# A change to a kernel

A Trainium2 kernel in raw Bass. Each change is traced through the code before it is run; then its result is given, and at the end why.

## The inputs

From the reference program:

~~~python
D_MODEL = 1024
BATCH = 1
SEQ = 512
DEPTH = 2
N_MIXERS = 2
N_CONV_LAYERS = (DEPTH + 1) // 2
N_ATTN_LAYERS = DEPTH // 2
CONV_WIDTH = 3
N_HEADS = 16
HEAD_DIM = D_MODEL // N_HEADS
GRID_W = 64
WIN_H_MAX = 8
WIN_W = 16
D_FF = 4 * D_MODEL
NORM_EPS = 1e-6
kernel_name = "hybrid_shortconv_natten2d_encoder"
_drawn_inputs = setup_inputs
def setup_inputs(seed: int = 0) -> dict:
    key = jax.random.key(seed)
    ks = jax.random.split(key, 16)
    d = D_MODEL
    f32 = jnp.float32
    nrm = lambda k, shp, s: jax.random.normal(k, shp, f32) * s
    return {
        "x": nrm(ks[0], (BATCH, SEQ, d), 1.0),
        "norm_mix": 1.0 + nrm(ks[1], (DEPTH, d), 0.05),
        "conv_w_in": nrm(ks[2], (N_CONV_LAYERS, d, 3 * d), d ** -0.5),
        "conv_w": nrm(ks[3], (N_CONV_LAYERS, CONV_WIDTH, d), CONV_WIDTH ** -0.5),
        "conv_w_out": nrm(ks[4], (N_CONV_LAYERS, d, d), d ** -0.5),
        "attn_w_qkv": nrm(ks[5], (N_ATTN_LAYERS, d, 3 * d), d ** -0.5),
        "attn_rpb": nrm(ks[6], (N_ATTN_LAYERS, N_HEADS, 2 * WIN_H_MAX - 1, 2 * WIN_W - 1), 0.5),
        "attn_w_o": nrm(ks[7], (N_ATTN_LAYERS, d, d), d ** -0.5),
        "norm_mlp": 1.0 + nrm(ks[8], (DEPTH, d), 0.05),
        "mlp_w_up": nrm(ks[9], (DEPTH, d, D_FF), d ** -0.5),
        "mlp_w_down": nrm(ks[10], (DEPTH, D_FF, d), D_FF ** -0.5),
        "norm_final": 1.0 + nrm(ks[11], (d,), 0.05),
    }
def setup_inputs(seed=0):
    import zlib
    import numpy as np
    out = dict(_drawn_inputs(seed))
    spreads = {}
    factors = {}
    for name, (base, spread) in spreads.items():
        noise = np.random.default_rng([zlib.crc32(name.encode()), seed]).standard_normal(out[name].shape)
        drawn = base * np.exp(spread * noise) if base else spread * noise
        out[name] = __import__('jax').numpy.asarray(drawn.astype(out[name].dtype))
    for name, factor in factors.items():
        out[name] = (out[name] * factor).astype(out[name].dtype)
    return out
~~~

## The kernel

This version passes the check below. Parts that the changes do not touch are left out, as marked.

~~~python
import concourse.bass as bass
from concourse import mybir
from contextlib import ExitStack
P = 128
D = 1024
SEQ = 512
KT = D // P
HEADS = 16
HD = D // HEADS
ROWS, GW, WIN = 8, 64, 16
CHUNKS = 4
EPS = 1e-6
W_CV = 0
W_B = 16
W_OUT = 24
W_MLP0 = 38
W_V = W_MLP0 + 22 * CHUNKS
W_QK = W_V + 8
W_WO = W_QK + 16
W_MLP1 = W_WO + 8
W_END = W_MLP1 + 22 * CHUNKS
SLOTS = 4
X_SLOTS = 4
NORMAL = ("P1", "P2", "P6", "P5", "P7", "P3", "P4")
LAST = ("P1", "P2", "P5", "P6", "P3", "P7", "P4")
N_SECOND = 1 + 2 * CHUNKS
ENDS = (0, CHUNKS, 2 * CHUNKS)
STARTS = (0, 1, CHUNKS + 1)
FIRST_BANK = {"P1": 0, "P6": 0, "P7": 0, "P4": 0, "P5": 2, "P3": 2, "P2": 4}
X_SLOT_OF = {"P1": 0, "P2": 1, "P6": 2, "P5": 3}
TARGET = {"P1": (0, 0), "P2": (0, 0), "P6": (0, 1), "P5": (1, 1), "P7": (1, 1), "P3": (0, 1), "P4": (1, 0)}
KEYS = [(0, 23), (8, 31), (24, 31), (40, 24)]
HALVES = [(0, 1), (2, 3)]
CHUNKS_OF = [[(ROWS * c0, P), (ROWS * c0 + P, ROWS * nk - P)] for c0, nk in KEYS]
PROB_W = max(2 * ROWS * (KEYS[a][1] + KEYS[b][1]) for a, b in HALVES)
BIAS_W = ROWS * (23 + 31 + 24)
MASKED = -1e30
def second_first(tc):
    if tc == 0:
        return W_OUT
    return W_MLP0 + 22 * (tc - 1) + 8 if tc <= CHUNKS else W_MLP1 + 22 * (tc - 1 - CHUNKS) + 8
def up_unit(n, c, m):
    return (W_MLP0 if n == 0 else W_MLP1) + 22 * c + m
# ... lines 44 to 55 left out
UNIT_OF_RING = [w for w in range(W_END) if ring_of(w) is not None]
def order_of(tc):
    return LAST if tc in ENDS else NORMAL
# ... lines 59 to 62 left out
ADDS_WO = 16 + 12 * CHUNKS + 4
def adds_after(tc, name):
    order = order_of(tc)
    done = order[:order.index(name) + 1]
    n = sum(2 for p in done if p != "P2" or tc in ENDS) + (2 if tc in ENDS and "P7" in done else 0)
    return adds_before(tc) + n
def first_bank(tc, name):
    return 2 if name == "P4" and tc in ENDS else FIRST_BANK[name]
def x_index(tc, pos):
    return X_SLOT_OF.get(order_of(tc)[pos], pos)
def product_end(tc, pos):
    return second_first(tc) + 2 * pos + 2
def encoder(nc, x, x_tok, wave, weights, blocks, small, gains, rpb, out):
    f32, f32r = mybir.dt.float32, mybir.dt.float32r
    ALU, ACT = mybir.AluOpType, mybir.ActivationFunctionType
    ctx = ExitStack()
    with ctx:
        def sb(name, shape, dt=f32):
            return ctx.enter_context(nc.sbuf_tensor(name, shape, dt))
        def sem(name):
            return ctx.enter_context(nc.semaphore(name))
        xs = sb("xs", [P, 4, D])
        a_h = sb("a_h", [P, KT, SEQ], f32r)
        a_l = sb("a_l", [P, KT, SEQ], f32r)
# ... lines 87 to 92 left out
        gb = sb("gb", [P, D])
# ... lines 94 to 97 left out
        nrm = sb("nrm", [P, 6, 4])
# ... lines 99 to 101 left out
        def stage(k):
            return raw_all[:, 4 * P * k:4 * P * (k + 1)].rearrange("p (s n) -> p s n", s=4)
        def first_form(t, w):
            return t[:, w % SLOTS, :].rearrange("p (k n) -> p k n", k=KT)
        def second_form(t, w):
            return t[:, w % SLOTS, :].rearrange("p (k n) -> p k n", k=2)
# ... lines 108 to 110 left out
        Y = [big[:, 6144 + 2048 * q:8192 + 2048 * q] for q in range(4)]
        T1, T2 = big[:, 14336:16384], big[:, 16384:18432]
        Y11, Y12, Y21, Y22 = Y
        Y_SOURCE = {"P1": Y11, "P2": Y21, "P6": T2, "P5": T1, "P7": Y12, "P3": Y22, "P4": Y21}
# ... lines 115 to 123 left out
        xn = [big[:, 4096:5120], big[:, 5120:6144], big[:, 0:1024], big[:, 1024:2048]]
        v_tile = [big[:, 6144 + D * t:6144 + D * (t + 1)] for t in range(4)]
        v_shift = [big[:, 10240 + D * s:10240 + D * (s + 1)] for s in range(4)]
        V_AT = [(v_tile[0], v_tile[1]), (v_shift[0], v_shift[1]), (v_shift[1], v_shift[2]),
# ... lines 128 to 132 left out
        BIAS_AT = [0, 8 * 23, 8 * 23, 8 * 54]
# ... lines 134 to 138 left out
        bank = [ctx.enter_context(nc.psum_tensor(f"bank{b}", [P, 512], f32)) for b in range(8)]
        score, tposed, attn_out = bank[2:4], bank[4:6], bank[6]
        sums, spread = bank[7][:, 0:4], bank[6]
        def norm_banks(n, half):
            if n == 3:
                return [(0, 1, 2, 7), (3, 4, 5, 6)][half]
            return [(4, 5, 6, 7), (2, 3, 0, 1)][half]
        WO_BANKS = [(0, 1, 7, 2), (3, 4, 5, 6)]
        V_BANKS = [(4, 5, 6, 7), (0, 1, 2, 3)]
        def q_bank(j):
            return 0 if j else 7
        def k_bank(j):
            return 1 if j else 6
        def up_bank(n, c, m):
            if c == 0 and m < 4:
                return norm_banks(2 * n + 1, 0)[m]
            return 6 + m % 2
# ... lines 156 to 162 left out
        rows_dram = nc.dram_tensor("bias_rows", [HEADS, ROWS, 31, ROWS], f32, kind="Internal").ap()
        bias_dram = nc.dram_tensor("bias_tiles", [P, HEADS, BIAS_W], f32, kind="Internal").ap()
# ... lines 165 to 169 left out
        gb_in = sem("gb_in")
# ... lines 171 to 182 left out
        sqa_zero = sem("sqa_zero")
# ... lines 184 to 189 left out
        unit_done = sem("unit_done")
        tile_done = sem("tile_done")
# ... lines 192 to 201 left out
        a_hi = sem("a_hi")
        a_ready = sem("a_ready")
# ... lines 204 to 208 left out
        x_lo = sem("x_lo")
        adds = sem("adds")
        sq_acc = sem("sq_acc")
        xn_ready = sem("xn_ready")
        tr_done = sem("tr_done")
        out_ready = sem("out_ready")
        v_got = sem("v_got")
        v_done = sem("v_done")
# ... lines 217 to 229 left out
        def gain(n, m):
            return par[:, n * KT + m:n * KT + m + 1]
# ... lines 232 to 241 left out
                     "P5": (t_sum, 3 * tc + 1), "P6": (t_sum, 3 * tc + 2), "P7": (t_sum, 3 * tc + 3),
                     "P4": (t4_in, 16 * (tc + 1))}[name]
            return Y_SOURCE[name][:, D * u:D * (u + 1)], *there
        def x_count(tc, pos):
            return {"P1": 4, "P2": 12, "P6": 15, "P5": 16}.get(order_of(tc)[pos], 13 + pos)
        def pos_of(tc, name):
            return order_of(tc).index(name)
        block = ctx.enter_context(nc.Block())
        @block.sync
        def _(sp):
            sp.dma_start(par[:], small).then_inc(par_in, 16)
            for k in range(KT):
                sp.dma_start(xT[:, k, :], x[k]).then_inc(x_in[k], 16)
                sp.dma_start(raw_all[:, 4 * P * k:4 * P * (k + 1)], wave[k]).then_inc(first_in[k], 16)
            for r in range(4, len(UNIT_OF_RING)):
                sp.wait_ge(w_split, UNIT_OF_RING[r - 4] + 1)
                sp.dma_start(raw_all[:, D * (r % 4):D * (r % 4 + 1)], weights[r]).then_inc(raw_in[r % 4], 16)
                if r == 8:
                    sp.wait_ge(ssq_added, KT - 1)
                    for t in range(4):
                        sp.dma_start(xs[:, t, :], x_tok[t]).then_inc(xs_in, 16)
            for t in range(3):
                sp.wait_ge(out_ready, t + 1)
                sp.dma_start(out[t], xn[t]).then_inc(stored, 16)
            for f in range(2):
                sp.wait_ge(out_ready, 4 + f)
                at = slice(512 * f, 512 * f + 512)
                sp.dma_start(out[3][:, at], xn[3][:, at]).then_inc(stored, 16)
            sp.wait_ge(stored, 16 * 5)
        @block.gpsimd
        def _(pool):
            def load_block(tc, q):
                pool.dma_start(Y[q], blocks[tc, q]).then_inc(y_in[q], 16)
            def load_gain(n):
                if n > 1:
                    pool.wait_ge(xn_ready, 4 * (n - 1))
                pool.dma_start(gb[:], gains[n - 1]).then_inc(gb_in, 16)
            def add_t4(tc):
                pool.wait_ge(t_sum, 3 * tc + 2)
                pool.wait_ge(w_split, second_first(tc) + 4)
                pool.dma_start(Y21, T2, accum_op=ALU.add).then_inc(t4_in, 16)
            def reload(tc):
                order = order_of(tc)
                for q, name in (((0, "P1"), (3, "P3"), (1, "P7"), (2, "P4")) if order is LAST else
                                ((0, "P1"), (1, "P7"), (3, "P3"), (2, "P4"))):
                    pool.wait_ge(w_split, product_end(tc, order.index(name)))
                    load_block(tc + 1, q)
# ... lines 289 to 306 left out
                               ).then_inc(masked_out, 16)
            for q in (0, 1, 3, 2):
                load_block(0, q)
            load_gain(1)
            pool.wait_ge(rows_in, 16 * ROWS)
            pool.wait_ge(masked_out, 16 * KT)
            for c in range(WIN):
                for blk in (0, 1, 3):
# ... lines 315 to 318 left out
                    src = rows_dram[:, :, first:first + WIN, :].rearrange("h r c k -> r h (c k)")
                    pool.dma_start(dst, src).then_inc(tiles_in, 16)
            add_t4(0)
            reload(0)
            load_gain(2)
            for tc in range(1, CHUNKS + 1):
                add_t4(tc)
                if tc < CHUNKS:
                    reload(tc)
            load_gain(3)
            pool.wait_ge(w_split, second_first(CHUNKS) + 14)
            pool.memset(v_shift[3][HD:P, :], 0.0).then_inc(shift_zero, 1)
            for half in range(2):
# ... lines 332 to 337 left out
            pool.wait_ge(tiles_in, 16 * 3 * WIN)
            pool.wait_ge(tr_done, 16)
            for j in range(KT):
                load_bias(j)
            pool.wait_ge(pv_done, 2 * KT)
            for q in (0, 1, 3, 2):
                load_block(CHUNKS + 1, q)
            load_gain(4)
            for tc in range(CHUNKS + 1, N_SECOND):
                add_t4(tc)
                if tc < N_SECOND - 1:
                    reload(tc)
        @block.tensor
        def _(pe):
            def three(dst, sh, sl, mh, ml, start, stop, again=False):
                nc.tensor.matmul(dst, sh, mh, start=start, stop=False, skip_group_check=again)
                nc.tensor.matmul(dst, sh, ml, start=False, stop=False, skip_group_check=again)
                return nc.tensor.matmul(dst, sl, mh, start=False, stop=stop, skip_group_check=again)
            def unit(w, b, half=None, ready=None):
                wh, wl = first_form(wh_all, w), first_form(wl_all, w)
                cols = slice(0, SEQ) if half is None else slice(256 * half, 256 * half + 256)
                pe.wait_ge(w_split, w + 1)
                for k in range(KT):
                    if ready is not None:
                        pe.wait_ge(a_ready, ready + k // 2 + 1)
                    last = three(bank[b][:, cols], wh[:, k, :], wl[:, k, :], a_h[:, k, cols], a_l[:, k, cols],
                                 k == 0, k == KT - 1, half is not None)
                if half != 0:
                    last.then_inc(unit_done, 1)
            def transposes(n, half):
                for t in range(2):
                    pe.wait_ge(xn_ready, 4 * (n - 1) + 2 * half + t + 1)
                    for k in range(KT):
                        b = norm_banks(n, half)[k // 2]
                        at = 256 * (k % 2) + P * t
                        last = nc.tensor.transpose(bank[b][:, at:at + P], xn[2 * half + t][:, P * k:P * k + P], ident[:])
                        if t and k % 2:
                            last.then_inc(tr_done, 1)
            def second(tc):
                order = order_of(tc)
                for pos, name in enumerate(order):
                    w = second_first(tc) + 2 * pos
                    b = first_bank(tc, name)
                    if name == "P1":
                        pe.wait_ge(adds, adds_before(tc))
                        if tc == 0:
                            pe.wait_ge(h_ready, 6)
                        else:
                            pe.wait_ge(relu_done, 8 * (tc - 1) + 6)
                    if name == "P5" and tc == 0:
                        pe.wait_ge(h_ready, 8)
                    if name == "P6":
                        pe.wait_ge(adds, adds_after(tc, "P1"))
                    if name == "P7":
                        pe.wait_ge(adds, adds_after(tc, "P6"))
                    if name == "P3":
                        pe.wait_ge(adds, adds_after(tc, "P5"))
                    if name == "P4":
                        pe.wait_ge(adds, adds_after(tc, "P3" if tc in ENDS else "P7"))
                    fresh = (name in ("P1", "P5") or (name == "P2" and tc in STARTS) or
                             (name == "P4" and tc in ENDS))
                    xh, xl = x_part(tc, pos, False), x_part(tc, pos, True)
                    def step(k, t):
                        wh, wl = second_form(wh_all, w + k // 2), second_form(wl_all, w + k // 2)
                        return three(bank[b + t][:], xh[:, k, P * t:P * t + P], xl[:, k, P * t:P * t + P],
                                     wh[:, k % 2, :], wl[:, k % 2, :], fresh and k == 0, k == 3, True)
                    if pos > 0:
                        pe.wait_ge(x_lo, 19 * tc + x_count(tc, pos))
                    if name == "P4" and tc in ENDS:
                        pe.wait_ge(w_split, w + 2)
                        for k in range(4):
                            last = step(k, 0)
                        last.then_inc(tile_done, 1)
                        if tc < N_SECOND - 1:
                            transposes(1 if tc == 0 else 2, 0)
                        for k in range(4):
                            last = step(k, 1)
                        last.then_inc(unit_done, 2)
                        continue
                    for k in range(4):
                        if k % 2 == 0:
                            pe.wait_ge(w_split, w + k // 2 + 1)
                        if pos == 0:
                            pe.wait_ge(x_lo, 19 * tc + k + 1)
                        for t in range(2):
                            last = step(k, t)
                        if k % 2:
                            last.then_inc(unit_done, 1)
            def mlp(n):
                norm = 2 * n + 1
                for c in range(CHUNKS):
                    if c == 0:
                        for m in range(3):
                            unit(up_unit(n, c, m), up_bank(n, c, m), 0, KT * norm)
                        transposes(norm, 1)
                        unit(up_unit(n, c, 3), up_bank(n, c, 3), 0, KT * norm)
                        for m in range(4):
                            unit(up_unit(n, c, m), up_bank(n, c, m), 1, KT * norm + 4)
                    for m in range(4 if c == 0 else 0, KT):
                        pe.wait_ge(relu_done, 32 * n + 8 * c + m - 1)
                        unit(up_unit(n, c, m), up_bank(n, c, m))
                    second(1 + CHUNKS * n + c)
            def values_unit(w, tiles, banks, ready):
                wh, wl = second_form(wh_all, w), second_form(wl_all, w)
                pe.wait_ge(w_split, w + 1)
                i = (w - W_V) % 4
                for j in range(2):
                    k = 2 * i + j
                    if ready is not None:
                        pe.wait_ge(a_ready, ready + max(i + 1, 2))
                    for t in tiles:
                        last = three(bank[banks[t]][:], a_h[:, k, P * t:P * t + P], a_l[:, k, P * t:P * t + P],
                                     wh[:, j, :], wl[:, j, :], k == 0, k == KT - 1)
                return last
# ... lines 452 to 533 left out
            second(0)
            mlp(0)
            for i in range(3):
                values_unit(W_V + i, (0, 1), V_BANKS[0], KT * 2)
            transposes(2, 1)
            values_unit(W_V + 3, (0, 1), V_BANKS[0], KT * 2).then_inc(v_done, 1)
            for i in range(4):
                values_unit(W_V + i, (2, 3), V_BANKS[0], KT * 2 + 4).then_inc(unit_done, 1)
            for i in range(4, 8):
                values_unit(W_V + i, range(4), V_BANKS[1], None).then_inc(unit_done, 1)
            pe.wait_ge(v_got, 4)
            unit(W_QK, q_bank(0))
# ... lines 546 to 599 left out
        def _(act):
            def hi(w):
                if w >= W_END:
                    return
                src, there, count = source(w)
                act.wait_ge(there, count)
                act.wait_ge(unit_done, w - 3)
                nc.scalar.activation(wh_all[:, w % SLOTS, :], src, ACT.Copy).then_inc(w_hi, 1)
# ... lines 608 to 612 left out
            def x_sums(tc, k):
                act.wait_ge(s_ready, 4 * tc + k + 1)
                if tc and k == 0:
                    act.wait_ge(unit_done, product_end(tc - 1, 6))
                nc.scalar.activation(x_part(tc, pos_of(tc, "P6"), False)[:, k, :], S2[:, k, :], ACT.Copy).then_inc(x_hi, 1)
                nc.scalar.activation(x_part(tc, pos_of(tc, "P5"), False)[:, k, :], S1[:, k, :], ACT.Copy).then_inc(x_hi, 1)
            def x_rest(tc, pos):
                src = {"P7": hraw[:, 0:4, 256:512], "P3": hraw[:, 4:8, 0:256], "P4": hraw[:, 4:8, 256:512]}[order_of(tc)[pos]]
                before = ("P1", "P2", "P6")[pos - 4]
                act.wait_ge(unit_done, product_end(tc, pos_of(tc, before)))
                nc.scalar.activation(x_part(tc, pos, False), src, ACT.Copy).then_inc(x_hi, 1)
            def squares(n, t, part):
                cols = slice(0, D) if part is None else slice(512 * part, 512 * part + 512)
                junk = xn[t][:, cols]
                nc.scalar.activation(junk, xs[:, t, cols], ACT.Square,
                                     accum_out=sqa[:, n - 1, part or 0, t:t + 1]).then_inc(sq_acc, 1)
            def root(n, half, at=None):
                act.wait_ge(var_ready, 1 + 2 * (n - 1) + half + 1)
                at = at or slice(2 * half, 2 * half + 2)
                nc.scalar.activation(nrm[:, 2, at], nrm[:, 1, at], ACT.Sqrt).then_inc(std_ready, 1)
            def a_round(n, half):
                for i in range(4):
                    act.wait_ge(tr_done, 8 * (n - 1) + 4 * half + i + 1)
                    nc.scalar.activation(a_h[:, 2 * i:2 * i + 2, 256 * half:256 * half + 256],
                                         bank[norm_banks(n, half)[i]][:].rearrange("p (k t) -> p k t", k=2),
                                         ACT.Copy).then_inc(a_hi, 1)
            def second(tc):
                first, order, n = second_first(tc), order_of(tc), {0: 1, CHUNKS: 2, 2 * CHUNKS: 4}.get(tc)
                for pos in range(7):
                    for u in range(2):
                        if n is not None and pos == 6:
                            continue
                        hi(first + 2 * pos + u + 4)
                        if (pos, u) == (0, 0):
                            x_sums(tc, 3)
                    if pos < 2:
                        x_rest(tc, pos + 4)
                    if pos == pos_of(tc, "P6"):
                        x_rest(tc, 6)
                    if n is not None and pos == 4:
                        act.wait_ge(sqa_zero, 1)
                        act.wait_ge(adds, adds_after(tc, "P3"))
                        squares(n, 0, None)
                        squares(n, 1, None)
                    if n is not None and pos == 5:
                        root(n, 0)
                        act.wait_ge(adds, adds_after(tc, "P7") - 2)
                        squares(n, 2, 1)
                        squares(n, 3, 1)
                if n is None:
                    return
                if n < 4:
                    a_round(n, 0)
                for t in range(2):
                    act.wait_ge(adds, adds_after(tc, "P7") + t + 1)
                    squares(n, 2 + t, 0)
                    if n == 4:
                        root(n, 1 + t, slice(2 + t, 3 + t))
                if n == 4:
                    return
                hi(first + 16)
                root(n, 1)
                hi(first + 17)
                a_round(n, 1)
            def mlp(n):
                for c in range(CHUNKS):
                    tc = 1 + CHUNKS * n + c
                    for m in range(KT):
                        w = up_unit(n, c, m)
                        act.wait_ge(unit_done, w + 1)
                        nc.scalar.activation(hraw[:, m, :], bank[up_bank(n, c, m)][:], ACT.Relu).then_inc(relu_done, 1)
                        hi(w + 4)
                        act.wait_ge(relu_done, 32 * n + 8 * c + m + 1)
                        nc.scalar.activation(hraw[:, m, :], hraw[:, m, :], ACT.Square).then_inc(h_ready, 1)
                        x_first(tc, m)
                        if m > 4:
                            x_sums(tc, m - 5)
                    second(tc)
# ... lines 691 to 751 left out
            for i in range(4):
                hi(W_WO + i + 4)
            act.wait_ge(adds, ADDS_WO + 6)
            squares(3, 0, None)
            squares(3, 1, None)
            root(3, 0)
            for i in range(4, 7):
                hi(W_WO + i + 4)
            a_round(3, 0)
            hi(W_WO + 11)
            act.wait_ge(adds, ADDS_WO + 8)
            squares(3, 2, None)
            squares(3, 3, None)
            root(3, 1)
            a_round(3, 1)
            mlp(1)
        @block.vector
        def _(dve):
            steps = [0]
            def link(instruction):
                steps[0] = steps[0] + 1
                instruction.then_inc(chain, 1)
                dve.wait_ge(chain, steps[0])
            def lo(w):
                if w >= W_END:
                    return
                s = w % SLOTS
                src, _, _ = source(w)
                dve.wait_ge(w_hi, w + 1)
                nc.vector.tensor_tensor(wl_all[:, s, :], src, wh_all[:, s, :].bitcast(f32), ALU.subtract).then_inc(w_split, 1)
# ... lines 782 to 788 left out
            def x_sums(tc, k):
                count = 7 + 3 * k if k < 3 else 15
                rest(tc, pos_of(tc, "P6"), slice(k, k + 1), S2[:, k:k + 1, :], count)
                rest(tc, pos_of(tc, "P5"), slice(k, k + 1), S1[:, k:k + 1, :], count + 1)
# ... lines 793 to 805 left out
            def x_rest(tc, pos):
                src = {"P7": hraw[:, 0:4, 256:512], "P3": hraw[:, 4:8, 0:256], "P4": hraw[:, 4:8, 256:512]}[order_of(tc)[pos]]
                if pos == 4:
                    dve.wait_ge(s_ready, 4 * tc + 4)
                rest(tc, pos, slice(0, 4), src, x_count(tc, pos))
# ... lines 811 to 822 left out
            def add(index, t, f, b):
                if index > 1:
                    dve.wait_ge(adds, index - 1)
                cols = slice(512 * f, 512 * f + 512)
                nc.vector.tensor_tensor(xs[:, t, cols], bank[b][:], xs[:, t, cols], ALU.add).then_inc(adds, 1)
            def evict(tc, pos):
                name = order_of(tc)[pos]
                if name == "P2" and tc not in ENDS:
                    return
                dve.wait_ge(unit_done, product_end(tc, pos))
                half, f = TARGET[name]
                both = name == "P7" and tc in ENDS
                for t in range(2):
                    add(adds_after(tc, name) - (4 if both else 2) + t, 2 * half + t, f, FIRST_BANK[name] + t)
                if both:
                    for t in range(2):
                        add(adds_after(tc, name) - 2 + t, 2 + t, 0, FIRST_BANK[name] + t)
            SQ_PER = (6, 6, 4, 6)
            def inverse_rms(n, half, at=None):
                before = sum(SQ_PER[:n - 1])
                if at is not None:
                    dve.wait_ge(sq_acc, before + 4 + half)
                elif SQ_PER[n - 1] == 4:
                    dve.wait_ge(sq_acc, before + 2 * half + 2)
                else:
                    dve.wait_ge(sq_acc, before + (2 if half == 0 else 6))
                at = at or slice(2 * half, 2 * half + 2)
                link(nc.vector.tensor_tensor(nrm[:, 0, at], sqa[:, n - 1, 0, at], sqa[:, n - 1, 1, at], ALU.add))
                nc.vector.tensor_scalar(nrm[:, 1, at], nrm[:, 0, at], 1.0 / D, EPS, ALU.mult, ALU.add).then_inc(var_ready, 1)
                dve.wait_ge(std_ready, 1 + 2 * (n - 1) + half + 1)
                link(nc.vector.reciprocal(nrm[:, 3, at], nrm[:, 2, at]))
                link(nc.vector.tensor_tensor(nrm[:, 4, at], nrm[:, 3, at], nrm[:, 3, at], ALU.mult))
                link(nc.vector.scalar_tensor_tensor(out=nrm[:, 4, at], in0=nrm[:, 4, at], scalar=-0.5, in1=nrm[:, 1, at],
                                                    op0=ALU.mult, op1=ALU.mult))
                link(nc.vector.scalar_tensor_tensor(out=nrm[:, 5, at], in0=nrm[:, 4, at], scalar=1.5, in1=nrm[:, 3, at],
                                                    op0=ALU.add, op1=ALU.mult))
            def normalised(n, t, signal):
                dve.wait_ge(gb_in, 16 * n)
                nc.vector.scalar_tensor_tensor(out=xn[t], in0=xs[:, t, :], scalar=nrm[:, 5, t:t + 1], in1=gb[:],
                                               op0=ALU.mult, op1=ALU.mult).then_inc(signal, 1)
            def a_rest(n, half):
                for i in range(4):
                    dve.wait_ge(a_hi, KT * n + 4 * half + i + 1)
                    at = slice(256 * half, 256 * half + 256)
                    nc.vector.tensor_tensor(a_l[:, 2 * i:2 * i + 2, at],
                                            bank[norm_banks(n, half)[i]][:].rearrange("p (k t) -> p k t", k=2),
                                            a_h[:, 2 * i:2 * i + 2, at].bitcast(f32), ALU.subtract).then_inc(a_ready, 1)
            def second(tc):
                first, order, n = second_first(tc), order_of(tc), {0: 1, CHUNKS: 2, 2 * CHUNKS: 4}.get(tc)
                signal = out_ready if n == 4 else xn_ready
                for pos in range(7):
                    for u in range(2):
                        if n is not None and pos == 6:
                            continue
                        if u == 1:
                            evict(tc, pos)
                        lo(first + 2 * pos + u + 3)
                        if (pos, u) == (0, 0):
                            x_sums(tc, 3)
                        if (pos, u) == (5, 0) and n is not None:
                            inverse_rms(n, 0)
                            normalised(n, 0, signal)
                            normalised(n, 1, signal)
                    if 1 <= pos < 3:
                        x_rest(tc, pos + 3)
                    if pos == pos_of(tc, "P6") + 1:
                        x_rest(tc, 6)
                if n is None:
                    return
                at = adds_after(tc, "P7")
                lo(first + 15)
                dve.wait_ge(tile_done, 1 if tc == 0 else 2 if tc == CHUNKS else 4)
                add(at, 2, 0, 2)
                if n == 4:
                    inverse_rms(n, 1, slice(2, 3))
                    normalised(n, 2, signal)
                    dve.wait_ge(unit_done, first + 14)
                    add(at + 1, 3, 0, 3)
                    inverse_rms(n, 2, slice(3, 4))
                    for f in (slice(0, 512), slice(512, D)):
                        nc.vector.scalar_tensor_tensor(out=xn[3][:, f], in0=xs[:, 3, f], scalar=nrm[:, 5, 3:4],
                                                       in1=gb[:, f], op0=ALU.mult, op1=ALU.mult).then_inc(signal, 1)
                    return
                a_rest(n, 0)
                dve.wait_ge(unit_done, first + 14)
                add(at + 1, 3, 0, 3)
                lo(first + 16)
                inverse_rms(n, 1)
                normalised(n, 2, signal)
                normalised(n, 3, signal)
                lo(first + 17)
                a_rest(n, 1)
            def mlp(n):
                for c in range(CHUNKS):
                    tc = 1 + CHUNKS * n + c
                    for m in range(KT):
                        w = up_unit(n, c, m)
                        dve.wait_ge(unit_done, w + 1)
                        if c or m:
                            lo(w + 3)
                        if 0 < m < 4:
                            sums_of_y(tc, m - 1)
                        if m < 4:
                            x_first(tc, m)
                        else:
                            sums_of_x(tc, m)
                        if m > 4:
                            x_sums(tc, m - 5)
                    second(tc)
# ... lines 932 to 1079 left out
            for i in range(4):
                lo(W_WO + i + 4)
            dve.wait_ge(unit_done, W_WO + 4)
            for t in range(4):
                add(ADDS_WO + t, t, 0, WO_BANKS[0][t])
            dve.wait_ge(tile_done, 3)
            for t in range(2):
                add(ADDS_WO + 4 + t, t, 1, WO_BANKS[1][t])
            inverse_rms(3, 0)
            normalised(3, 0, xn_ready)
            normalised(3, 1, xn_ready)
            for i in range(4, 7):
                lo(W_WO + i + 4)
            a_rest(3, 0)
            dve.wait_ge(unit_done, W_WO + 8)
            for t in range(2, 4):
                add(ADDS_WO + 4 + t, t, 1, WO_BANKS[1][t])
            lo(W_WO + 11)
            inverse_rms(3, 1)
            normalised(3, 2, xn_ready)
            normalised(3, 3, xn_ready)
            a_rest(3, 1)
            mlp(1)
def kernel(x, norm_mix, conv_w_in, conv_w, conv_w_out, attn_w_qkv, attn_rpb, attn_w_o, norm_mlp,
           mlp_w_up, mlp_w_down, norm_final):
    import numpy as np
    import concourse.bacc as bacc
    from concourse.bass_utils import run_bass_kernel_spmd
    def units(w, rows, cols):
        block = w[P * KT * rows:P * KT * (rows + 1), P * cols:P * (cols + 1)]
        return block.reshape(KT, P, P).transpose(1, 0, 2).reshape(P, KT * P)
    def wide(w, rows, cols):
        block = w[2 * P * rows:2 * P * (rows + 1), 512 * cols:512 * (cols + 1)]
        return block.reshape(2, P, 512).transpose(1, 0, 2).reshape(P, 1024)
    def quarters(w):
        return [np.concatenate([wide(w, 2 * a, b), wide(w, 2 * a + 1, b)], axis=1) for a in range(2) for b in range(2)]
    w_in, w_qkv = conv_w_in[0], attn_w_qkv[0]
    order = []
    for m in range(KT):
        order += [units(w_in, 0, KT + m), units(w_in, 0, 2 * KT + m)]
    order += [units(w_in, 0, m) for m in range(KT)]
    order += [units(mlp_w_up[0], 0, m) for m in range(CHUNKS * KT)]
    w_v = w_qkv[:, 2 * D:]
    order += [wide(w_v, i, b) for b in range(2) for i in range(4)]
    for j in range(KT):
        order += [units(w_qkv, 0, j), units(w_qkv, 0, KT + j)]
    order += [wide(attn_w_o[0], i, b) for b in range(2) for i in range(4)]
    order += [units(mlp_w_up[1], 0, m) for m in range(CHUNKS * KT)]
    weights = np.stack(order)
    wave = np.stack(order[:4]).reshape(4, P, KT, P).transpose(2, 1, 0, 3).reshape(KT, P, 4 * P)
    seconds = [conv_w_out[0]] + [mlp_w_down[n][D * c:D * (c + 1)] for n in range(2) for c in range(CHUNKS)]
    blocks = np.stack([np.stack(quarters(w)) for w in seconds])
    x_tok = x[0].reshape(ROWS, GW, D).transpose(1, 0, 2).reshape(4, P, D)
    x_t = x[0].reshape(ROWS, GW, D).transpose(2, 1, 0).reshape(KT, P, SEQ)
    vectors = [norm_mix[0], norm_mlp[0], norm_mix[1], norm_mlp[1], norm_final, *conv_w[0]]
    small = np.stack(vectors).reshape(8, KT, P).transpose(2, 0, 1).reshape(P, 8 * KT)
    gains = np.stack([np.broadcast_to(v, (P, D)) for v in vectors[1:5]])
    arrays = {"x": x_t, "x_tok": x_tok, "wave": wave, "weights": weights, "blocks": blocks, "small": small,
              "gains": gains, "rpb": attn_rpb[0].transpose(0, 2, 1)}
    arrays = {name: np.ascontiguousarray(a) for name, a in arrays.items()}
    nc = bacc.Bacc("TRN2", target_bir_lowering=False, num_devices=1)
    args = [nc.dram_tensor(name, a.shape, mybir.dt.from_np(a.dtype), kind="ExternalInput").ap()
            for name, a in arrays.items()]
    out = nc.dram_tensor("out", (4, P, D), mybir.dt.float32, kind="ExternalOutput").ap()
    encoder(nc, *args, out)
    got = run_bass_kernel_spmd(nc, [arrays], core_ids=[0]).results[0]["out"]
    return np.ascontiguousarray(got.reshape(GW, ROWS, D).transpose(1, 0, 2).reshape(1, SEQ, D))
~~~

## The check

Each version is built for the chip and then run in the instruction-level simulator with its race detector on. The run must end, and the outputs must be finite and agree with the reference within bounds. A version can fail by a data race, a semaphore race, a deadlock, NaN or inf, wrong values, a read of memory that it has not written, or a refusal by the build. The simulator fills memory that was never written with NaN and refuses most reads of bytes that still belong to an earlier tile. The race detector takes semaphore waits and drains, with what follows from them, as order. Queue order serves between TensorE's matmuls and transposes, except in the row-tile case below; on another engine it does not order a compute instruction's write after an earlier compute instruction's read, whatever the distance. It also counts as data races, when nothing orders them, two engines on one PSUM bank and 32-partition quadrant, reads included; two matmuls from different row tiles of one tiling mode into one bank and quadrant; and two Pool instructions in which different Q7 cores both read or both write the same 16 partitions, the cores being counted from each operand's start partition. A wait on an engine's compute instruction covers its earlier compute instructions. Most reads of SBUF or PSUM bytes last written under another tensor's name are refused, padding included.

## Change 1, to the kernel above

~~~diff
--- before.py
+++ after.py
@@ -209,7 +209,9 @@
         x_lo = sem("x_lo")
         adds = sem("adds")
         sq_acc = sem("sq_acc")
-        xn_ready = sem("xn_ready")
+        rms_ready = sem("rms_ready")
+        xn_even = sem("xn_even")
+        xn_odd = sem("xn_odd")
         tr_done = sem("tr_done")
         out_ready = sem("out_ready")
         v_got = sem("v_got")
@@ -242,6 +244,8 @@
                      "P5": (t_sum, 3 * tc + 1), "P6": (t_sum, 3 * tc + 2), "P7": (t_sum, 3 * tc + 3),
                      "P4": (t4_in, 16 * (tc + 1))}[name]
             return Y_SOURCE[name][:, D * u:D * (u + 1)], *there
+        def a_place(n, half):
+            return KT + 2 * KT * (n - 1) + KT * half
         def x_count(tc, pos):
             return {"P1": 4, "P2": 12, "P6": 15, "P5": 16}.get(order_of(tc)[pos], 13 + pos)
         def pos_of(tc, name):
@@ -272,10 +276,6 @@
         def _(pool):
             def load_block(tc, q):
                 pool.dma_start(Y[q], blocks[tc, q]).then_inc(y_in[q], 16)
-            def load_gain(n):
-                if n > 1:
-                    pool.wait_ge(xn_ready, 4 * (n - 1))
-                pool.dma_start(gb[:], gains[n - 1]).then_inc(gb_in, 16)
             def add_t4(tc):
                 pool.wait_ge(t_sum, 3 * tc + 2)
                 pool.wait_ge(w_split, second_first(tc) + 4)
@@ -307,7 +307,7 @@
                                ).then_inc(masked_out, 16)
             for q in (0, 1, 3, 2):
                 load_block(0, q)
-            load_gain(1)
+            pool.dma_start(gb[:], gains).then_inc(gb_in, 16)
             pool.wait_ge(rows_in, 16 * ROWS)
             pool.wait_ge(masked_out, 16 * KT)
             for c in range(WIN):
@@ -320,12 +320,10 @@
                     pool.dma_start(dst, src).then_inc(tiles_in, 16)
             add_t4(0)
             reload(0)
-            load_gain(2)
             for tc in range(1, CHUNKS + 1):
                 add_t4(tc)
                 if tc < CHUNKS:
                     reload(tc)
-            load_gain(3)
             pool.wait_ge(w_split, second_first(CHUNKS) + 14)
             pool.memset(v_shift[3][HD:P, :], 0.0).then_inc(shift_zero, 1)
             for half in range(2):
@@ -342,7 +340,6 @@
             pool.wait_ge(pv_done, 2 * KT)
             for q in (0, 1, 3, 2):
                 load_block(CHUNKS + 1, q)
-            load_gain(4)
             for tc in range(CHUNKS + 1, N_SECOND):
                 add_t4(tc)
                 if tc < N_SECOND - 1:
@@ -359,14 +356,14 @@
                 pe.wait_ge(w_split, w + 1)
                 for k in range(KT):
                     if ready is not None:
-                        pe.wait_ge(a_ready, ready + k // 2 + 1)
+                        pe.wait_ge(a_ready, ready + max(k + 1, 2))
                     last = three(bank[b][:, cols], wh[:, k, :], wl[:, k, :], a_h[:, k, cols], a_l[:, k, cols],
                                  k == 0, k == KT - 1, half is not None)
                 if half != 0:
                     last.then_inc(unit_done, 1)
             def transposes(n, half):
                 for t in range(2):
-                    pe.wait_ge(xn_ready, 4 * (n - 1) + 2 * half + t + 1)
+                    pe.wait_ge(xn_odd if t else xn_even, 2 * (n - 1) + half + 1)
                     for k in range(KT):
                         b = norm_banks(n, half)[k // 2]
                         at = 256 * (k % 2) + P * t
@@ -428,11 +425,11 @@
                 for c in range(CHUNKS):
                     if c == 0:
                         for m in range(3):
-                            unit(up_unit(n, c, m), up_bank(n, c, m), 0, KT * norm)
+                            unit(up_unit(n, c, m), up_bank(n, c, m), 0, a_place(norm, 0))
                         transposes(norm, 1)
-                        unit(up_unit(n, c, 3), up_bank(n, c, 3), 0, KT * norm)
+                        unit(up_unit(n, c, 3), up_bank(n, c, 3), 0, a_place(norm, 0))
                         for m in range(4):
-                            unit(up_unit(n, c, m), up_bank(n, c, m), 1, KT * norm + 4)
+                            unit(up_unit(n, c, m), up_bank(n, c, m), 1, a_place(norm, 1))
                     for m in range(4 if c == 0 else 0, KT):
                         pe.wait_ge(relu_done, 32 * n + 8 * c + m - 1)
                         unit(up_unit(n, c, m), up_bank(n, c, m))
@@ -444,7 +441,7 @@
                 for j in range(2):
                     k = 2 * i + j
                     if ready is not None:
-                        pe.wait_ge(a_ready, ready + max(i + 1, 2))
+                        pe.wait_ge(a_ready, ready + max(k + 1, 4))
                     for t in tiles:
                         last = three(bank[banks[t]][:], a_h[:, k, P * t:P * t + P], a_l[:, k, P * t:P * t + P],
                                      wh[:, j, :], wl[:, j, :], k == 0, k == KT - 1)
@@ -534,11 +531,11 @@
             second(0)
             mlp(0)
             for i in range(3):
-                values_unit(W_V + i, (0, 1), V_BANKS[0], KT * 2)
+                values_unit(W_V + i, (0, 1), V_BANKS[0], a_place(2, 0))
             transposes(2, 1)
-            values_unit(W_V + 3, (0, 1), V_BANKS[0], KT * 2).then_inc(v_done, 1)
+            values_unit(W_V + 3, (0, 1), V_BANKS[0], a_place(2, 0)).then_inc(v_done, 1)
             for i in range(4):
-                values_unit(W_V + i, (2, 3), V_BANKS[0], KT * 2 + 4).then_inc(unit_done, 1)
+                values_unit(W_V + i, (2, 3), V_BANKS[0], a_place(2, 1)).then_inc(unit_done, 1)
             for i in range(4, 8):
                 values_unit(W_V + i, range(4), V_BANKS[1], None).then_inc(unit_done, 1)
             pe.wait_ge(v_got, 4)
@@ -630,18 +627,19 @@
                 act.wait_ge(var_ready, 1 + 2 * (n - 1) + half + 1)
                 at = at or slice(2 * half, 2 * half + 2)
                 nc.scalar.activation(nrm[:, 2, at], nrm[:, 1, at], ACT.Sqrt).then_inc(std_ready, 1)
+            def normalised(n, t):
+                act.wait_ge(rms_ready, 2 * (n - 1) + t // 2 + 1)
+                nc.scalar.activation(xn[t], xs[:, t, :], ACT.Copy, scale=nrm[:, 5, t:t + 1]).then_inc(xn_even, 1)
             def a_round(n, half):
-                for i in range(4):
-                    act.wait_ge(tr_done, 8 * (n - 1) + 4 * half + i + 1)
-                    nc.scalar.activation(a_h[:, 2 * i:2 * i + 2, 256 * half:256 * half + 256],
-                                         bank[norm_banks(n, half)[i]][:].rearrange("p (k t) -> p k t", k=2),
-                                         ACT.Copy).then_inc(a_hi, 1)
+                at = slice(256 * half, 256 * half + 256)
+                for k in range(KT):
+                    act.wait_ge(tr_done, 8 * (n - 1) + 4 * half + k // 2 + 1)
+                    src = bank[norm_banks(n, half)[k // 2]][:, 256 * (k % 2):256 * (k % 2) + 256]
+                    nc.scalar.activation(a_h[:, k, at], src, ACT.Copy, scale=gain(n, k)).then_inc(a_hi, 1)
             def second(tc):
-                first, order, n = second_first(tc), order_of(tc), {0: 1, CHUNKS: 2, 2 * CHUNKS: 4}.get(tc)
-                for pos in range(7):
+                first, n = second_first(tc), {0: 1, CHUNKS: 2, 2 * CHUNKS: 4}.get(tc)
+                for pos in range(7 if n is None else 5):
                     for u in range(2):
-                        if n is not None and pos == 6:
-                            continue
                         hi(first + 2 * pos + u + 4)
                         if (pos, u) == (0, 0):
                             x_sums(tc, 3)
@@ -649,20 +647,23 @@
                         x_rest(tc, pos + 4)
                     if pos == pos_of(tc, "P6"):
                         x_rest(tc, 6)
-                    if n is not None and pos == 4:
-                        act.wait_ge(sqa_zero, 1)
-                        act.wait_ge(adds, adds_after(tc, "P3"))
-                        squares(n, 0, None)
-                        squares(n, 1, None)
-                    if n is not None and pos == 5:
-                        root(n, 0)
-                        act.wait_ge(adds, adds_after(tc, "P7") - 2)
-                        squares(n, 2, 1)
-                        squares(n, 3, 1)
                 if n is None:
                     return
+                act.wait_ge(sqa_zero, 1)
+                act.wait_ge(adds, adds_after(tc, "P3"))
+                squares(n, 0, None)
+                squares(n, 1, None)
+                root(n, 0)
+                hi(first + 14)
+                if n < 4:
+                    normalised(n, 0)
+                hi(first + 15)
                 if n < 4:
                     a_round(n, 0)
+                act.wait_ge(adds, adds_after(tc, "P7") - 2)
+                squares(n, 2, 1)
+                squares(n, 3, 1)
+                hi(first + 16)
                 for t in range(2):
                     act.wait_ge(adds, adds_after(tc, "P7") + t + 1)
                     squares(n, 2 + t, 0)
@@ -670,9 +671,9 @@
                         root(n, 1 + t, slice(2 + t, 3 + t))
                 if n == 4:
                     return
-                hi(first + 16)
                 root(n, 1)
                 hi(first + 17)
+                normalised(n, 2)
                 a_round(n, 1)
             def mlp(n):
                 for c in range(CHUNKS):
@@ -755,14 +756,17 @@
             squares(3, 0, None)
             squares(3, 1, None)
             root(3, 0)
-            for i in range(4, 7):
-                hi(W_WO + i + 4)
+            normalised(3, 0)
+            hi(W_WO + 8)
+            hi(W_WO + 9)
             a_round(3, 0)
+            hi(W_WO + 10)
             hi(W_WO + 11)
             act.wait_ge(adds, ADDS_WO + 8)
             squares(3, 2, None)
             squares(3, 3, None)
             root(3, 1)
+            normalised(3, 2)
             a_round(3, 1)
             mlp(1)
         @block.vector
@@ -838,7 +842,7 @@
                     for t in range(2):
                         add(adds_after(tc, name) - 2 + t, 2 + t, 0, FIRST_BANK[name] + t)
             SQ_PER = (6, 6, 4, 6)
-            def inverse_rms(n, half, at=None):
+            def variance(n, half, at=None):
                 before = sum(SQ_PER[:n - 1])
                 if at is not None:
                     dve.wait_ge(sq_acc, before + 4 + half)
@@ -849,40 +853,39 @@
                 at = at or slice(2 * half, 2 * half + 2)
                 link(nc.vector.tensor_tensor(nrm[:, 0, at], sqa[:, n - 1, 0, at], sqa[:, n - 1, 1, at], ALU.add))
                 nc.vector.tensor_scalar(nrm[:, 1, at], nrm[:, 0, at], 1.0 / D, EPS, ALU.mult, ALU.add).then_inc(var_ready, 1)
+            def inverse_rms(n, half, at=None):
+                at = at or slice(2 * half, 2 * half + 2)
                 dve.wait_ge(std_ready, 1 + 2 * (n - 1) + half + 1)
                 link(nc.vector.reciprocal(nrm[:, 3, at], nrm[:, 2, at]))
                 link(nc.vector.tensor_tensor(nrm[:, 4, at], nrm[:, 3, at], nrm[:, 3, at], ALU.mult))
                 link(nc.vector.scalar_tensor_tensor(out=nrm[:, 4, at], in0=nrm[:, 4, at], scalar=-0.5, in1=nrm[:, 1, at],
                                                     op0=ALU.mult, op1=ALU.mult))
-                link(nc.vector.scalar_tensor_tensor(out=nrm[:, 5, at], in0=nrm[:, 4, at], scalar=1.5, in1=nrm[:, 3, at],
-                                                    op0=ALU.add, op1=ALU.mult))
-            def normalised(n, t, signal):
-                dve.wait_ge(gb_in, 16 * n)
-                nc.vector.scalar_tensor_tensor(out=xn[t], in0=xs[:, t, :], scalar=nrm[:, 5, t:t + 1], in1=gb[:],
-                                               op0=ALU.mult, op1=ALU.mult).then_inc(signal, 1)
+                nc.vector.scalar_tensor_tensor(out=nrm[:, 5, at], in0=nrm[:, 4, at], scalar=1.5, in1=nrm[:, 3, at],
+                                               op0=ALU.add, op1=ALU.mult).then_inc(rms_ready, 1)
+                dve.wait_ge(rms_ready, 2 * (n - 1) + half + 1)
+            def normalised(n, t):
+                nc.vector.tensor_scalar(xn[t], xs[:, t, :], nrm[:, 5, t:t + 1], None, ALU.mult).then_inc(xn_odd, 1)
+            def result(t, f=slice(0, D)):
+                dve.wait_ge(gb_in, 16)
+                nc.vector.scalar_tensor_tensor(out=xn[t][:, f], in0=xs[:, t, f], scalar=nrm[:, 5, t:t + 1], in1=gb[:, f],
+                                               op0=ALU.mult, op1=ALU.mult).then_inc(out_ready, 1)
             def a_rest(n, half):
-                for i in range(4):
-                    dve.wait_ge(a_hi, KT * n + 4 * half + i + 1)
-                    at = slice(256 * half, 256 * half + 256)
-                    nc.vector.tensor_tensor(a_l[:, 2 * i:2 * i + 2, at],
-                                            bank[norm_banks(n, half)[i]][:].rearrange("p (k t) -> p k t", k=2),
-                                            a_h[:, 2 * i:2 * i + 2, at].bitcast(f32), ALU.subtract).then_inc(a_ready, 1)
+                at = slice(256 * half, 256 * half + 256)
+                for k in range(KT):
+                    dve.wait_ge(a_hi, a_place(n, half) + (k | 1) + 1)
+                    src = bank[norm_banks(n, half)[k // 2]][:, 256 * (k % 2):256 * (k % 2) + 256]
+                    nc.vector.scalar_tensor_tensor(out=a_l[:, k, at], in0=src, scalar=gain(n, k),
+                                                   in1=a_h[:, k, at].bitcast(f32), op0=ALU.mult,
+                                                   op1=ALU.subtract).then_inc(a_ready, 1)
             def second(tc):
-                first, order, n = second_first(tc), order_of(tc), {0: 1, CHUNKS: 2, 2 * CHUNKS: 4}.get(tc)
-                signal = out_ready if n == 4 else xn_ready
-                for pos in range(7):
+                first, n = second_first(tc), {0: 1, CHUNKS: 2, 2 * CHUNKS: 4}.get(tc)
+                for pos in range(7 if n is None else 5):
                     for u in range(2):
-                        if n is not None and pos == 6:
-                            continue
                         if u == 1:
                             evict(tc, pos)
                         lo(first + 2 * pos + u + 3)
                         if (pos, u) == (0, 0):
                             x_sums(tc, 3)
-                        if (pos, u) == (5, 0) and n is not None:
-                            inverse_rms(n, 0)
-                            normalised(n, 0, signal)
-                            normalised(n, 1, signal)
                     if 1 <= pos < 3:
                         x_rest(tc, pos + 3)
                     if pos == pos_of(tc, "P6") + 1:
@@ -890,26 +893,38 @@
                 if n is None:
                     return
                 at = adds_after(tc, "P7")
-                lo(first + 15)
-                dve.wait_ge(tile_done, 1 if tc == 0 else 2 if tc == CHUNKS else 4)
-                add(at, 2, 0, 2)
+                variance(n, 0)
+                lo(first + 13)
+                inverse_rms(n, 0)
                 if n == 4:
+                    result(0)
+                    result(1)
+                    evict(tc, 5)
+                    dve.wait_ge(tile_done, 4)
+                    add(at, 2, 0, 2)
+                    variance(n, 1, slice(2, 3))
                     inverse_rms(n, 1, slice(2, 3))
-                    normalised(n, 2, signal)
+                    result(2)
                     dve.wait_ge(unit_done, first + 14)
                     add(at + 1, 3, 0, 3)
+                    variance(n, 2, slice(3, 4))
                     inverse_rms(n, 2, slice(3, 4))
-                    for f in (slice(0, 512), slice(512, D)):
-                        nc.vector.scalar_tensor_tensor(out=xn[3][:, f], in0=xs[:, 3, f], scalar=nrm[:, 5, 3:4],
-                                                       in1=gb[:, f], op0=ALU.mult, op1=ALU.mult).then_inc(signal, 1)
+                    result(3, slice(0, 512))
+                    result(3, slice(512, D))
                     return
+                normalised(n, 1)
+                lo(first + 14)
+                evict(tc, 5)
                 a_rest(n, 0)
+                lo(first + 15)
+                dve.wait_ge(tile_done, n)
+                add(at, 2, 0, 2)
                 dve.wait_ge(unit_done, first + 14)
                 add(at + 1, 3, 0, 3)
                 lo(first + 16)
+                variance(n, 1)
                 inverse_rms(n, 1)
-                normalised(n, 2, signal)
-                normalised(n, 3, signal)
+                normalised(n, 3)
                 lo(first + 17)
                 a_rest(n, 1)
             def mlp(n):
@@ -1085,19 +1100,20 @@
             dve.wait_ge(tile_done, 3)
             for t in range(2):
                 add(ADDS_WO + 4 + t, t, 1, WO_BANKS[1][t])
+            variance(3, 0)
             inverse_rms(3, 0)
-            normalised(3, 0, xn_ready)
-            normalised(3, 1, xn_ready)
-            for i in range(4, 7):
-                lo(W_WO + i + 4)
+            normalised(3, 1)
+            lo(W_WO + 8)
+            lo(W_WO + 9)
             a_rest(3, 0)
+            lo(W_WO + 10)
             dve.wait_ge(unit_done, W_WO + 8)
             for t in range(2, 4):
                 add(ADDS_WO + 4 + t, t, 1, WO_BANKS[1][t])
             lo(W_WO + 11)
+            variance(3, 1)
             inverse_rms(3, 1)
-            normalised(3, 2, xn_ready)
-            normalised(3, 3, xn_ready)
+            normalised(3, 3)
             a_rest(3, 1)
             mlp(1)
 def kernel(x, norm_mix, conv_w_in, conv_w, conv_w_out, attn_w_qkv, attn_rpb, attn_w_o, norm_mlp,
@@ -1133,7 +1149,7 @@
     x_t = x[0].reshape(ROWS, GW, D).transpose(2, 1, 0).reshape(KT, P, SEQ)
     vectors = [norm_mix[0], norm_mlp[0], norm_mix[1], norm_mlp[1], norm_final, *conv_w[0]]
     small = np.stack(vectors).reshape(8, KT, P).transpose(2, 0, 1).reshape(P, 8 * KT)
-    gains = np.stack([np.broadcast_to(v, (P, D)) for v in vectors[1:5]])
+    gains = np.broadcast_to(norm_final, (P, D))
     arrays = {"x": x_t, "x_tok": x_tok, "wave": wave, "weights": weights, "blocks": blocks, "small": small,
               "gains": gains, "rpb": attn_rpb[0].transpose(0, 2, 1)}
     arrays = {name: np.ascontiguousarray(a) for name, a in arrays.items()}
~~~

### Trace

1. Hunks in order.
- Semaphores: `xn_ready` goes; `rms_ready`, `xn_even`, `xn_odd` arrive.
- `a_place(n, half)` gives new bases for `a_hi` and `a_ready`.
- Pool: `load_gain` and its `xn_ready` waits go; one DMA fills `gb`.
- PE: `unit`, `transposes`, `values_unit` and their callers get new thresholds.
- ACT: a new `normalised` writes `xn[0]` and `xn[2]`; `a_round` makes 8 scaled copies; `second` and the WO tail are reordered.
- DVE: `variance` is split from `inverse_rms`; `normalised` writes the odd tiles; `result` is new; `a_rest` applies the gain; `second` and the WO tail are reordered.
- Host: `gains` becomes `norm_final` broadcast to (P, D).

2. Gain values. Old `gains[n - 1]` was `vectors[n]`. `small` puts `vectors[n][128k + p]` at `par[p, 8n + k]`, which `gain(n, k)` names. After `transposes`, a bank's partition is channel p of block k, with block k at columns `256 * (k % 2)` onward. For n = 1, 2, 3 this selects norm_mlp[0], norm_mix[1], norm_mlp[1]. The final norm takes `norm_final` from `gb`. `a_l` is gain times bank minus `a_h`, so the pair still sums to the scaled value. The values are right.

3. Counts of `a_hi` and `a_ready`. The old base for n = 1 was `KT * 1` = 8, so norm 0 adds 8. The new base is 8 + 16(n-1) + 8·half: 8, 16, 24, 32, 40, 48. Each half now adds 8. The old n = 3 base of 24 was 8 + 8 + 8, so nothing adds to these counters between norms, attention included. Counts agree.

4. The other new counters. `rms_ready` after n = 1 is 2, after n = 2 is 4; n = 3 brings 5 and 6, n = 4 brings 7, 8, 9. ACT waits for `2 * (n - 1) + t // 2 + 1`: n = 3, t = 0 gives 5. `xn_even` and `xn_odd` each gain 2 per norm, and PE waits for `2 * (n - 1) + half + 1`: n = 3, half 1 gives 6. One engine raises each, so no wait can be met by a mixture. `tr_done` still gains 4 per half, and `k // 2 + 1` reaches 4 at k = 7. `chain` loses one link, and its Python count loses it too.

5. Can ACT, DVE and PE meet on a PSUM bank in the norm? ACT reads block k after `tr_done` for bank k // 2. DVE waits `a_place(n, half) + (k | 1) + 1`: 2 for k = 0 and 1, 8 for k = 6 and 7, so both ACT reads of that bank are done. PE's up unit m = 0 writes `norm_banks(norm, 0)[0]` after `ready + 2`, so after DVE read blocks 0 and 1; its last k waits for ready + 8, which covers units 1 to 3. For `values_unit`, banks 4 and 5 hold blocks 0 to 3, and `max(k + 1, 4)` covers them. Banks 6 and 7 are written only after half 1's first four blocks are ready. No collision.

6. Could `transposes` overwrite a bank not yet evicted? At tc = 0, half 0 writes banks 4 to 7. P2's banks 4 and 5 are evicted before `variance(n, 0)`, hence before `rms_ready` and both `xn` signals. `evict(tc, 5)` now follows `normalised(n, 1)`, but reads banks 0 and 1, which only half 1's transposes (2, 3, 0, 1) write. Those wait for signals after `add(at)`, `add(at + 1)` and the eviction. For n = 2, bank 7 held an up result: ACT's Relu read precedes its `xn_even` increment. Safe.

7. Deadlock in `second`, tc = 0, first = 24. The ACT loop ends at `hi(37)`, the DVE loop at `lo(36)`, after evicting P3. ACT squares; DVE `variance`; ACT `root`; DVE `lo(37)` needs `hi(37)`, already issued, then `inverse_rms`. ACT's `hi(38)` needs `unit_done` 35, P7's first unit, whose inputs and split are ready. Then ACT `normalised(1, 0)`, and `hi(39)` needs 36. DVE writes `xn[1]`, runs `lo(38)` and evicts P7. PE's P4 needs `w_split` 38, given by `lo(37)`; its first half and transposes let ACT's `a_round` run, then DVE's `a_rest`. `lo(39)` has its `hi`. `tile_done` 1 equals n. ACT's `hi(40)` needs 37, reached by P4's `then_inc(unit_done, 2)`. `lo(40)` precedes `variance(n, 1)`, so PE gets units 38 to 40 before half 1's transposes; `lo(41)` precedes the second `a_rest`. No cycle. tc = 4 has the same shape: first + 14 = W_V and `tile_done` 2.

8. WO tail. `normalised(3, 0)` and `normalised(3, 1)` now precede `hi(W_WO + 8)` and `lo(W_WO + 8)`, so half 0's transposes never wait for those units. `hi` and `lo` of W_WO + 10 follow `a_round` and `a_rest`; the first user is up unit m = 2, after half 0 is ready. `lo(W_WO + 11)` precedes `variance(3, 1)`. PE's own WO lines are left out; the printed orders make no loop.

9. n = 4. `first + 14` is W_END, so the extra `hi` calls return. `variance` half 1 waits `sq_acc` 16 + 5, met by `squares(4, 2, 0)`; half 2 waits 22. `var_ready` thresholds are 8, 9, 10. `out_ready` reaches 5, as sync expects, and `gb_in` needs 16 once.

10. Writes after writes or reads. ACT squares leave junk in `xn[0]`; the later scaled write follows `rms_ready`, which DVE reaches through `sq_acc`. The same chain covers `xn[1]`, `xn[2]` and `xn[3]`. ACT's read of `nrm[:, 5]` precedes the next norm's rewrite, because DVE first waits for later ACT squares. In `nrm`, the final STT is followed by a DVE wait on `rms_ready`, so `normalised(n, 1)` reads settled data, which the Trainium skill requires even on one Vector queue. Later `xs` adds follow PE products that waited for both `xn` signals. Closed.

11. Pool's removed waits. The memset of `v_shift[3]` (big columns 13312 to 14336, inside Y22) keeps `w_split` at `second_first(CHUNKS) + 14`, which covers every Y22 split and, through `w_hi`, the ACT reads. `add_t4` keeps `t_sum` and `w_split`; `load_bias` keeps `tr_done` 16. `gb` has no other printed writer. Lines 332 to 337 are left out.

12. Operand legality. The Trainium skill allows a `[P, 1]` scale on ACTIVATE, with PSUM sources. `a_rest` has one PSUM tensor; `a_h` and `par` are in SBUF at partition 0. `par` is loaded at the start, and `gain` already serves norm 0; the lines of norm 0 that use it are left out, but everything here follows norm 0's completion. `tensor_scalar` with `None` as second scalar is a form the printed code does not otherwise use; nothing printed speaks against it.

13. Weighing. No fault was found. The riskiest new access is DVE reading a bank that ACT also reads per block, closed by `dve.wait_ge(a_hi, a_place(n, half) + (k | 1) + 1)`. The remaining doubt is in left-out users of the changed counters and in builder checks. The forecast is a pass.

Verdict before the run: it passes the check (chance of passing: 84 in 100).

### Result

The version passed the check. It also gave the right result on a Trainium2 chip.

## Why change 1 passed

A near version failed with a data race:

~~~text
PsumBankConflict: PSUM bank conflict (core 0): DVE READ(bank4) and the earlier Activation READ(bank4) both use PSUM bank 4, partitions 0-31, and nothing orders them: the earlier instruction is Activation instruction #88 and engine DVE is only synchronized with Activation instructions through #87.
Prior Instruction I-6592 : ACT Activation wait:S[tr_done]>=1 out=[dt.float32r@a_h_set+512:[[4096, 128], [1, 256]]] in=[dt.float32@bank4_set+256:[[512, 128], [1, 256]], 0, dt.float32@par_set+9:[[64, 128], [1, 1]], 0] func=ActivationFunctionType.Copy  update:S[a_hi]++1
[cut]
~~~

From that version to this one:

~~~diff
--- before.py
+++ after.py
@@ -873,5 +873,5 @@
                 at = slice(256 * half, 256 * half + 256)
                 for k in range(KT):
-                    dve.wait_ge(a_hi, a_place(n, half) + k + 1)
+                    dve.wait_ge(a_hi, a_place(n, half) + (k | 1) + 1)
                     src = bank[norm_banks(n, half)[k // 2]][:, 256 * (k % 2):256 * (k % 2) + 256]
                     nc.vector.scalar_tensor_tensor(out=a_l[:, k, at], in0=src, scalar=gain(n, k),
~~~

The change splits each norm bank into two blocks: `a_round` now issues one scaled ACT copy per `k`, and `a_rest` one DVE subtract per `k`. Blocks 0 and 1 share a bank, at columns 0 and 256. The tightest place is therefore a DVE read of block 0 beside the ACT read of block 1.

The passing line is `dve.wait_ge(a_hi, a_place(n, half) + (k | 1) + 1)`. For n = 1, half 0, the base is 8. Blocks 0 and 1 both wait for 10, so ACT has finished both reads of the bank.

The near version waited `a_place(n, half) + k + 1`, which is 9 for block 0. That covers ACT only through its copy of block 0. The message shows just this: the prior ACT instruction I-6592 reads `bank4_set+256` with scale at `par_set+9`, which is `gain(1, 1)`, so k = 1. The DVE read of bank 4 is synchronized through ACT instruction #87, one short of #88. The message does not print the DVE instruction; it is likely `a_rest` with k = 0.

The deciding rule stands in the message and the checker's text: two engines on one bank and quadrant need an order, reads included. The Trainium skill's PSUM page reports the same ScalarE and VectorE read collision measured on trn2. Before the change, one ACT copy and one DVE subtract took a whole bank, so `a_hi` per bank was enough.

The trace in hindsight. The forecast was right. Step 5 decided it: it counts the wait as 2 for k = 0 and 1 and 8 for k = 6 and 7, and step 13 names the same line as the riskiest, which the near version confirms.



Recounted: bases 8, 16, 24, 32, 40, 48; `rms_ready` up to 9; `sq_acc` 21 and 22; `unit_done` 35, 36, 37 for `hi(38)` to `hi(40)`.

Steps 8, 11 and 12 rested partly on left-out lines. The pass settles, for the check, their open doubts: PE's WO order, other users of `gb`, the waits for `par`, and `tensor_scalar` with `None`. The chip run gave the right result too.

To carry over. When an evacuation by two engines is split from one instruction per PSUM bank to several, check that the second engine's wait counts every read by the first in that bank, not only the block about to be read.
